# A change to a kernel

A Trainium2 kernel in raw Bass. Each change is traced through the code before it is run; then its result is given, and at the end why.

## The inputs

From the reference program:

~~~python
D_MODEL = 1024
BATCH = 1
SEQ = 512
DEPTH = 2
DEC_BATCH = 8
DEC_SEQ = 1
PAST_LEN = 2048
PAGE_SIZE = 128
N_A_LAYERS = DEPTH // 2
N_B_LAYERS = DEPTH - N_A_LAYERS
CHUNK = 128
SGU_WIDTH = 2 * D_MODEL
SGU_GROUPS = 8
SGU_GROUP_DIM = SGU_WIDTH // SGU_GROUPS
N_HEADS = 8
QK_NOPE = 128
QK_ROPE = 64
V_HEAD = 128
Q_LORA = D_MODEL // 2
KV_LORA = D_MODEL // 4
ROPE_THETA = 10000.0
Q_BLOCK = 128
ATTN_SCALE = (QK_NOPE + QK_ROPE) ** -0.5
D_FF = 11 * D_MODEL // 4
CONV_W = 3
EPS = 1e-6
kernel_name = "yoco_sgu_mla_convffn_step"
_drawn_inputs = setup_inputs
def setup_inputs(seed: int = 0) -> dict:
    key = jax.random.key(seed)
    ks = iter(jax.random.split(key, 40))
    f32 = jnp.float32
    def nrm(shape, scale):
        return jax.random.normal(next(ks), shape, f32) * scale
    def gain(shape):
        return 1.0 + 0.1 * jax.random.normal(next(ks), shape, f32)
    n_pages = PAST_LEN // PAGE_SIZE
    n_used = DEC_BATCH * n_pages
    n_pool = n_used + max(1, n_used // 4)
    page_table = jax.random.permutation(next(ks), n_pool)[:n_used].reshape(DEC_BATCH, n_pages).astype(jnp.int32)
    return {
        'x_prompt': nrm((BATCH, SEQ, D_MODEL), 1.0),
        'x_sample': nrm((DEC_BATCH, DEC_SEQ, D_MODEL), 1.0),
        'cache_ckv': nrm((n_pool, PAGE_SIZE, KV_LORA), 1.0),
        'cache_kr': nrm((n_pool, PAGE_SIZE, QK_ROPE), 1.0),
        'state_conv': nrm((DEPTH, DEC_BATCH, CONV_W - 1, 2 * D_FF), 1.0),
        'page_table': page_table,
        'pre_mix_g': gain((DEPTH, D_MODEL)),
        'post_mix_g': gain((DEPTH, D_MODEL)),
        'pre_ffn_g': gain((DEPTH, D_MODEL)),
        'post_ffn_g': gain((DEPTH, D_MODEL)),
        'w_in_a': nrm((N_A_LAYERS, D_MODEL, 2 * SGU_WIDTH), D_MODEL ** -0.5),
        'sgu_g': gain((N_A_LAYERS, SGU_WIDTH)),
        'w_s': nrm((N_A_LAYERS, SGU_GROUPS, CHUNK, CHUNK), CHUNK ** -0.5),
        'b_s': gain((N_A_LAYERS, SGU_GROUPS, CHUNK)),
        'w_out_a': nrm((N_A_LAYERS, SGU_WIDTH, D_MODEL), SGU_WIDTH ** -0.5),
        'kv_in_g': gain((D_MODEL,)),
        'w_dkv': nrm((D_MODEL, KV_LORA + QK_ROPE), D_MODEL ** -0.5),
        'kv_g': gain((KV_LORA,)),
        'w_uk': nrm((KV_LORA, N_HEADS, QK_NOPE), KV_LORA ** -0.5),
        'w_uv': nrm((KV_LORA, N_HEADS, V_HEAD), KV_LORA ** -0.5),
        'w_dq': nrm((N_B_LAYERS, D_MODEL, Q_LORA), D_MODEL ** -0.5),
        'q_g': gain((N_B_LAYERS, Q_LORA)),
        'w_uq': nrm((N_B_LAYERS, Q_LORA, N_HEADS * (QK_NOPE + QK_ROPE)), Q_LORA ** -0.5),
        'w_o': nrm((N_B_LAYERS, N_HEADS * V_HEAD, D_MODEL), (N_HEADS * V_HEAD) ** -0.5),
        'w_up': nrm((DEPTH, D_MODEL, 2 * D_FF), D_MODEL ** -0.5),
        'conv_w': nrm((DEPTH, CONV_W, 2 * D_FF), CONV_W ** -0.5),
        'conv_b': nrm((DEPTH, 2 * D_FF), 0.01),
        'w_down': nrm((DEPTH, D_FF, D_MODEL), D_FF ** -0.5),
    }
def setup_inputs(seed=0):
    import zlib
    import numpy as np
    out = dict(_drawn_inputs(seed))
    spreads = {}
    factors = {'conv_b': 4.62}
    for name, (base, spread) in spreads.items():
        noise = np.random.default_rng([zlib.crc32(name.encode()), seed]).standard_normal(out[name].shape)
        drawn = base * np.exp(spread * noise) if base else spread * noise
        out[name] = __import__('jax').numpy.asarray(drawn.astype(out[name].dtype))
    for name, factor in factors.items():
        out[name] = (out[name] * factor).astype(out[name].dtype)
    return out
~~~

## The kernel

This version passes the check below. Parts that the changes do not touch are left out, as marked.

~~~python
from contextlib import ExitStack
import numpy as np
import concourse.bass as bass
from concourse import mybir
ALU = mybir.AluOpType
ACT = mybir.ActivationFunctionType
F32 = mybir.dt.float32
F32R = mybir.dt.float32r
I32 = mybir.dt.int32
AX_X = mybir.AxisListType.X
P = 128
D = 1024
KD = D // P
SEQ, NS = 512, 8
T = SEQ + NS
HB = T // 2
DEPTH = 2
EPS = 1e-6
GW = 2048
KG = GW // P
GROUPS = 8
DFF = 2816
KF = DFF // P
NF = 2 * KF
H, NOPE, ROPE = 8, 128, 64
# ... lines 26 to 29 left out
SCALE = float(NOPE + ROPE) ** -0.5
# ... lines 31 to 46 left out
C_ST = C_CW + DEPTH * 3 * NF
C_END = C_ST + DEPTH * NS * 2 * NF
NBLK = (C_END + P - 1) // P
GROUPS_SQ = [("x0", KD, D), ("v", KG, GW), ("m_sgu", KD, D), ("x1", KD, D), ("m_ffn0", KD, D), ("x2", KD, D),
# ... lines 51 to 56 stand in the diff
        ("kv_g", 2), ("q_g", 4), ("conv_b", DEPTH * NF), ("conv_w", DEPTH * 3 * NF), ("state_conv", DEPTH * NS * 2 * NF)]
def pack_pieces():
    pieces, col = [], 0
    for name, rows in ROWS:
        r = 0
        while r < rows:
            n = min(rows - r, P - col % P)
# ... lines 64 to 104 left out
def trunk(nc, a, outs):
    ctx = ExitStack()
    with ctx:
# ... lines 108 to 125 left out
        xh, xl = sb("xh", [KD, T], F32R), sb("xl", [KD, T], F32R)
# ... lines 127 to 129 left out
        pt = sb("pt", [C_END])
        cst = sb("cst", [CONST_COLS])
        ones = sb("ones", [P])
# ... lines 133 to 135 left out
        sq, sqa, ut = sb("sq", [2, T]), sb("sqa", [T]), sb("ut", [2, T])
        arena = top[0]
        ident, perm = cst[:, 0:P], cst[:, P:2 * P]
# ... lines 139 to 149 left out
        xn, xs, _ = plan(arena, ("xn", [4, D], F32), ("xs", [D], F32))
        acth, actl, ab, cc, _ = plan(
# ... lines 152 to 154 left out
        pr, _ = plan(tmp_base + 3 * size([T]), ("pr", [T], F32))
        csn, _ = plan(tmp_base + 3 * size([T]), ("csn", [5, P], F32))
# ... lines 157 to 161 left out
        lat_h, lat_l, ckb, ckt, krt, uv, uk, qc, qh, ql, smp, pgt, cksn, small, _ = plan(
# ... lines 163 to 178 left out
        qn, qrr, qr, _ = plan(xg_base, ("qn", [H, T], F32), ("qrr", [4, T], F32), ("qr", [4, T], F32))
# ... lines 180 to 186 left out
        yn, _ = plan(arena, ("yn", [5, D], F32))
        psum = ctx.enter_context(nc.psum_tensor("psum", [P, 8, 512], F32))
        def S(name):
            return ctx.enter_context(nc.semaphore(name))
# ... lines 191 to 193 left out
        d_gate, d_bc, d_out, d_state, cv_sent = (S(n) for n in ("d_gate", "d_bc", "d_out", "d_state", "cv_sent"))
# ... lines 195 to 197 left out
        sq_done, sq_added, ss_done, ln_done, r_ready = S("sq_done"), S("sq_added"), S("ss_done"), S("ln_done"), S("r_ready")
        x_new, u_mul, xh_ready, xl_ready, xkh_ready, xkl_ready = (S(n) for n in (
# ... lines 200 to 203 left out
        evac_sgu, z_done, u_gelu, zs_ready, zT_done, vn_ready = (S(n) for n in (
# ... lines 205 to 208 left out
        evac_up, state_in, tails, conv_step, conv_done, gelu_done, prod_done, acth_ready, actl_ready = (S(n) for n in (
            "evac_up", "state_in", "tails", "conv_step", "conv_done", "gelu_done", "prod_done", "acth_ready", "actl_ready"))
        csT_done, csn_ready, csn_sent, m_ready = S("csT_done"), S("csn_ready"), S("csn_sent"), S("m_ready")
# ... lines 212 to 218 left out
        kv_done, kv_read_a, kv_read_v, nT_done, n_ready, n_sent = (S(n) for n in (
            "kv_done", "kv_read_a", "kv_read_v", "nT_done", "n_ready", "n_sent"))
        c_high, c_low, cT_done, kt_a, kt_v, sc_done = (S(n) for n in ("c_high", "c_low", "cT_done", "kt_a", "kt_v", "sc_done"))
        mx_done, mx_all, neg_ready, e_done, own_ready, tot_ready, rec_ready, foldr_ready, dg_ready = (S(n) for n in (
            "mx_done", "mx_all", "neg_ready", "e_done", "own_ready", "tot_ready", "rec_ready", "foldr_ready", "dg_ready"))
        idr_ready = S("idr_ready")
        okn_sent = [S(f"okn_sent{i}") for i in range(2)]
        pT_done, pts_h, pts_l, pv_done, osn_ready, olp_done, olT_ready, os_done, os_ready = (S(n) for n in (
            "pT_done", "pts_h", "pts_l", "pv_done", "osn_ready", "olp_done", "olT_ready", "os_done", "os_ready"))
# ... lines 228 to 234 stand in the diff
        def f32(ap):
            return ap.bitcast(F32)
        def halves(ap):
            return ap.rearrange("p (h t) -> p h t", h=2)
        def acc(slot):
            return psum[:, 2 * slot:2 * slot + 2, 0:HB]
        def st(k, g):
            return small[:, LAG * k + g % LAG:LAG * k + g % LAG + 1]
        def conv_rows(l, k):
            return C_CW + (l * 3 + k) * NF
# ... lines 245 to 260 stand in the diff
        def _(sp):
            def free(n):
                wait(sp, w_low, n - (STAGES - 1))
            def put(n, slot, src, k, cols=P, off=0):
                dst = ws[:, slot, off:off + k * cols].rearrange("p (k c) -> p k c", c=cols)
                sp.dma_start(dst, src.rearrange("(k p) c -> p k c", p=P)).then_inc(d_stage[slot], 16)
            sp.dma_start(cst[:, :], a["consts"]).then_inc(d_const, 16)
            for c in range(4):
                sp.dma_start(xn[:, c, :], a["x_prompt"][0, c * P:(c + 1) * P, :]).then_inc(d_x[c], 16)
            sp.dma_start(xs[0:NS, :], a["x_sample"][:, 0, :]).then_inc(d_xs, 16)
# ... lines 271 to 286 left out
            def mlp(l):
                up, down = a["w_up"][l], a["w_down"][l]
# ... lines 289 to 300 left out
            for t in range(3):
# ... lines 302 to 305 left out
                else:
                    for c in range(2):
                        dst = ws[:, n % STAGES, :].rearrange("p (k c) -> p k c", c=P)[:, :, c * ROPE:(c + 1) * ROPE]
                        sp.dma_start(dst, w_dkv[:, CL:CL + ROPE].rearrange("(k p) c -> p k c", p=P)).then_inc(
# ... lines 310 to 327 left out
            sp.wait_ge(d_pages, 16)
            for g in range(NG):
                if g < CN_SLOTS:
                    sp.wait_ge(w_low, U_O)
                else:
                    sp.wait_ge(c_low, g - CN_SLOTS + 1)
                for j in range(CH):
                    page = sp.value_load(pgt[0:1, g * CH + j:g * CH + j + 1], min_val=0, max_val=a["cache_ckv"].shape[0] - 1)
                    sp.dma_start(cn[:, g % CN_SLOTS, j, 0:CL], a["cache_ckv"][bass.ds(page, 1), :, :].rearrange(
                        "o p c -> (o p) c")).then_inc(d_cn[g % CN_SLOTS], 16)
                    sp.dma_start(cn[:, g % CN_SLOTS, j, CL:CL + ROPE], a["cache_kr"][bass.ds(page, 1), :, :].rearrange(
                        "o p c -> (o p) c")).then_inc(d_cn[g % CN_SLOTS], 16)
            sp.wait_ge(c_low, NG)
            sp.wait_ge(sc_done, NG)
            for t in range(KD):
                n = U_O + t
# ... lines 344 to 357 stand in the diff
            def mlp(l):
                def tile(i, u):
                    q = NF * l + 4 * i + u
                    f = (u % 2) * KF + 2 * i + u // 2
                    wait(pool, conv_done, q - 1)
                    st = pt[:, C_ST + l * NS * 2 * NF:C_ST + (l + 1) * NS * 2 * NF].rearrange(
                        "p (s k f) -> p s k f", s=NS, k=2)
                    dst = ab[:, u % 2, 2 + SEQ:].rearrange("p (s k) -> p s k", k=3)
                    pool.tensor_copy(dst[:, :, 0:2], st[:, :, :, bass.ds(f, 1)].rearrange("p s k o -> p s (k o)")).then_inc(state_in, 1)
                    pool.wait_ge(evac_up, q + 1)
                    pool.tensor_copy(cs[:, 0:2, bass.ds(f, 1)].rearrange("p k o -> p (k o)"), ab[:, u % 2, SEQ:SEQ + 2])
                    pool.tensor_copy(cs[:, 2:2 + NS, bass.ds(f, 1)].rearrange("p k o -> p (k o)"), dst[:, :, 2]).then_inc(tails, 1)
                if l == 0:
                    pool.wait_ge(pack_ready, 4)
                    pool.wait_ge(usl_ready, KG)
# ... lines 373 to 377 left out
                pool.wait_ge(x_new, KD * (1 + 2 * l))
# ... lines 379 to 385 left out
                pool.dma_start(outs["new_conv_prompt"][l, 0].rearrange("k (f c) -> (k f) c", c=P),
                               csn[0:2 * NF, 0, :]).then_inc(csn_sent, 16)
                for g in range(4):
                    for e in range(2):
                        pool.dma_start(outs["new_conv_sample"][l, 2 * g + e, 1].rearrange("(f c) -> f c", c=P),
                                       csn[e * NF:(e + 1) * NF, g + 1, :]).then_inc(csn_sent, 16)
# ... lines 392 to 419 left out
        def _(pe):
# ... lines 421 to 434 left out
            def two_units(n, rh, rl, ready):
                pe.wait_ge(w_low, n + 2)
                for k in range(KD):
                    for sem, v in ready:
                        pe.wait_ge(sem, v + k + 1)
                    for e in range(2):
                        mm = product(n + e, e, (n + e) % 2, k, k, rh, rl, k == 0, k == KD - 1)
                        if k == KD - 1:
# ... lines 443 to 452 stand in the diff
            def pack(g):
                for b in range(4 * g, min(4 * g + 4, NBLK)):
                    rows = min(P, C_END - b * P)
                    mm = pe.transpose(psum[:, 4 + g % 2, (b % 4) * P:(b % 4) * P + rows], pn[0:rows, b, :], ident[0:rows, 0:rows])
                mm.then_inc(packT_done, 1)
            pe.wait_ge(d_xs, 16)
            for t in range(KD):
# ... lines 460 to 466 left out
                pe.transpose(psum[:, 2 * (t % 2) + 1, 0:NS], xs[0:NS, t * P:(t + 1) * P], ident[0:NS, 0:NS]).then_inc(xT_done, 1)
# ... lines 468 to 474 left out
            for t in range(2, 4):
                pe.wait_ge(evac_sgu, t - 1)
                unit(U_V + t, t % 2, t % 2, range(KD), xh, xl, True, True)
            pe.wait_ge(d_pack1, PACK1)
            for g in range(1, 4):
                wait(pe, pack_ready, g - 1)
# ... lines 481 to 486 left out
            with pe.Fori(1, 4) as i:
                for u in range(4):
                    t = 4 * i + u
                    pe.wait_ge(evac_sgu, t - 1)
# ... lines 491 to 495 left out
            def gate_tile(i, u, first=False):
                j = 4 * i + u
                pe.wait_ge(zs_ready, j + 1)
                wait(pe, vn_ready, j)
# ... lines 500 to 503 left out
                pe.wait_ge(evac_sgu, U_U + j - 1)
                unit(U_U + j, u % 2, u % 2, range(KD), xh, xl, True, True)
                if first:
                    rms("v")
                    pe.wait_ge(r_ready, GI["v"] + 1)
# ... lines 509 to 512 left out
                wait(pe, mix_read, j)
# ... lines 514 to 524 left out
            pe.wait_ge(vs_ready, KG)
            wait(pe, vn_ready, KG)
            pe.wait_ge(mix_read, KG)
            pe.wait_ge(ln_done, GI["v"] + 1)
            for g in range(4):
                for c in range(4):
                    mm = pe.transpose(psum[0:NS, 4 + g, c * P:(c + 1) * P], vsn[:, 4 * g + c, :], ident)
                mm.then_inc(vsT_done, 1)
            def wo_tile(i, e, first=False):
                t = 2 * i + e
                wait(pe, m_ready, MB["m_sgu"] + t - 1)
# ... lines 536 to 543 stand in the diff
                    wo_tile(i, e)
            pe.wait_ge(cv_ready, 4)
            rms("m_sgu")
            def mlp(l):
                p = 1 + 2 * l
                par = U_UP[l] % 2
                pe.wait_ge(m_ready, MB["m_attn" if l else "m_sgu"] + KD)
                two_units(U_UP[l], xh, xl, [(xl_ready, KD * p)])
                rms("x1" if l == 0 else "x3")
                def up(i, u):
                    q = 4 * i + u
                    pe.wait_ge(evac_up, NF * l + q - 1)
# ... lines 556 to 558 left out
                with pe.Fori(1, NF // 4) as i:
# ... lines 560 to 563 left out
                def down(i, e, first=False):
                    t = 2 * i + e
                    if not first:
                        wait(pe, m_ready, MB[g] + t - 1)
# ... lines 568 to 575 stand in the diff
                                      cs[:, :, :].rearrange("p k f -> p (k f)")[:, b * 2 * NF:(b + 1) * 2 * NF], ident)
                mm.then_inc(csT_done, 1)
                down(0, 1, first=False)
                with pe.Fori(1, 4) as i:
                    for e in range(2):
                        down(i, e)
# ... lines 582 to 584 left out
            pe.wait_ge(m_ready, MB["m_ffn0"] + KD)
# ... lines 586 to 651 left out
            def new_rows(c):
                cols, t0, bank = (P, (c - 1) * P, 4 + c % 2) if c else (NS, SEQ, 4)
# ... lines 654 to 659 left out
            for s in range(NS):
                for c in range(3):
                    rows = P if c < 2 else ROPE
# ... lines 663 to 755 left out
            for g in range(16):
# ... lines 757 to 764 left out
                for c in range(KC):
                    if g < 8:
                        lw, r = uk[:, c, g * P:(g + 1) * P], ckt[:, c, 0:SEQ]
                    else:
                        tk, hf = (g - 8) // 2, g % 2
# ... lines 770 to 816 left out
            for t in range(KD):
                if t >= 2:
                    pe.wait_ge(m_ready, MB["m_attn"] + t - 1)
                unit(U_O + t, (U_O + t) % 2, t % 2, range(KD), xh, xl, True, True, ready=[(ol_ready, 0)] if t == 0 else None)
# ... lines 821 to 836 stand in the diff
                act.wait_ge(memset_done, 1)
            def split(n, slot4, slot2, stage_value):
                act.wait_ge(d_stage[slot4], stage_value)
                wait(act, mm_done, n - 1)
                act.activation(wh[:, slot2, :], ws[:, slot4, :], ACT.Copy).then_inc(w_high, 1)
# ... lines 842 to 848 left out
            def rms(name, dst):
                g = GI[name]
                act.activation(warm[:, :], ones[:, 0:1], ACT.Ln)
                act.wait_ge(ss_done, g + 1)
# ... lines 853 to 860 stand in the diff
                name = f"x{p}"
                for t in range(KD):
                    if p:
                        act.wait_ge(x_new, KD * (p - 1) + t + 1)
# ... lines 865 to 868 left out
                            act.wait_ge(pack_ready, 1)
                    if p == 2:
                        act.activation(xkh[:, t, :], x[:, t, :], ACT.Copy, scale=pt[:, G_KVIN + t:G_KVIN + t + 1]).then_inc(xkh_ready, 1)
# ... lines 872 to 880 stand in the diff
                act.activation(halves(m_dst), acc(slot), ACT.Copy).then_inc(m_ready, 1)
            for k, (src, r0, b, lo, n) in enumerate(PACK):
                act.dma_start(pn[lo:lo + n, b, :], rows_of(a[src] if len(a[src].shape) > 1 else a[src].rearrange("(o k) -> o k", o=1))[r0:r0 + n, :]).then_inc(
# ... lines 884 to 888 left out
            act.activation(pt[:, 0:512], psum[:, 4, :], ACT.Copy).then_inc(pack_ready, 1)
            for t in range(KD):
                act.wait_ge(xT_done, t + 1)
                act.activation(x[:, t, SEQ:T], psum[:, 2 * (t % 2) + 1, 0:NS], ACT.Copy).then_inc(xin_s, 1)
            split(0, 0, 0, staged(0))
            split(1, 1, 1, staged(1))
# ... lines 895 to 901 stand in the diff
                fixed_wait()
                act.wait_ge(z_done, j + 1)
                act.activation(sq[:, u % 2, :], zv[:, bass.ds(j, 1), :].rearrange("p o t -> p (o t)"), ACT.Square).then_inc(sq_done, 1)
            for u in range(4):
# ... lines 906 to 908 left out
                value_tile(0, u)
            for g in range(1, 4):
                act.wait_ge(packT_done, g + 1)
                n = min(512, C_END - 512 * g)
                act.activation(pt[:, 512 * g:512 * g + n], psum[:, 4 + g % 2, 0:n], ACT.Copy).then_inc(pack_ready, 1)
# ... lines 914 to 917 left out
            def gate_tile(i, u, first=False):
                j = 4 * i + u
                if first:
# ... lines 921 to 923 left out
                    act.activation(rn[:, 0:4], psum[:, 5, :].rearrange("p (c t) -> p c t", c=4)[:, :, 0], ACT.Copy).then_inc(rn_ready, 1)
                    act.wait_ge(rn_ready, 1)
                act.wait_ge(zT_done, j + 1)
                wait(act, mix_done, j)
# ... lines 928 to 932 left out
                act.wait_ge(evac_sgu, KG + j + 1)
                wait(act, us_prod, j)
# ... lines 935 to 937 left out
                act.activation(ush[:, bass.ds(j, 1), :].rearrange("p o t -> p (o t)"), sq[:, 0, :], ACT.Copy).then_inc(ush_ready, 1)
# ... lines 939 to 944 left out
            def wo(i):
                for e in range(2):
                    t = 2 * i + e
                    last = isinstance(t, int) and t == KD - 1
                    ahead(U_WO, 4, i, 2 * e)
                    if not last:
                        ahead(U_WO, 4, i, 2 * e + 1)
                    act.wait_ge(mm_done, U_WO + 2 * t + 2)
                    raw("m_sgu", t, e, m_raw[:, t, :] if isinstance(t, int) else m_raw[:, bass.ds(t, 1), :].rearrange("p o t -> p (o t)"))
                    if last:
                        ahead(U_WO, 4, i, 2 * e + 1)
            with act.Fori(0, 3) as i:
                wo(i)
            wo(3)
            rms("m_sgu", r2)
            update(1)
            def mlp(l):
                def high_product(j):
                    act.wait_ge(prod_done, KF * l + j + 1)
                    fixed_wait()
                    act.activation(acth[:, bass.ds(j, 1), :].rearrange("p o t -> p (o t)"), pr[:, :], ACT.Copy).then_inc(acth_ready, 1)
                def tile(i, u, first=False):
# ... lines 967 to 970 left out
                    if u % 2 == 0:
                        if not first:
                            high_product(j - 1)
                        act.wait_ge(conv_done, NF * l + q + 1)
# ... lines 975 to 982 left out
                def down(i, e, guard=False):
                    t = 2 * i + e
                    last = isinstance(t, int) and t == KD - 1
                    for w in range(3 if last else 4):
                        if guard:
                            ahead_static(U_DN[l] + 4 * t + w)
                        else:
                            ahead(U_DN[l], 8, i, 4 * e + w)
                    act.wait_ge(mm_done, U_DN[l] + 4 * t + 4)
                    raw(g, t, e, m_raw[:, bass.ds(t, 1), :].rearrange("p o t -> p (o t)") if not isinstance(t, int) else m_raw[:, t, :])
                    if last:
                        ahead_static(U_DN[l] + 4 * t + 3)
# ... lines 995 to 997 left out
                act.activation(csn[0:2 * NF, 4, :], psum[0:2 * NF, 7, 0:P], ACT.Copy).then_inc(csn_ready, 1)
# ... lines 999 to 1002 left out
                for e in range(2):
                    down(3, e, guard=True)
# ... lines 1005 to 1008 left out
            rms("x2", r1)
            for t in range(KC):
# ... lines 1011 to 1016 stand in the diff
            for t in range(KQ):
                act.wait_ge(evac_dq, t + 1)
                square(cqr[:, t, :], "cq", t, t % 2)
                act.activation(cqh[:, t, :], cqr[:, t, :], ACT.Copy, scale=pt[:, G_Q + t:G_Q + t + 1]).then_inc(cqh_ready, 1)
# ... lines 1021 to 1027 left out
            for g in range(4):
# ... lines 1029 to 1031 left out
                act.activation(ukt[:, 2 * g:2 * g + 2, :].rearrange("p a b -> p (a b)"), psum[:, 4 + g, :], ACT.Copy).then_inc(ukt_ready, 1)
            def new_rows(c):
# ... lines 1034 to 1036 left out
                if c:
                    act.activation(okn[:, (c - 1) % 2, :], psum[:, 4 + c % 2, 0:320], ACT.Copy).then_inc(n_ready, 1)
                else:
                    act.activation(cksn[0:NS, :], psum[0:NS, 4, 0:320], ACT.Copy).then_inc(n_ready, 1)
            act.wait_ge(evac_uq, 12)
            act.activation(ident_r[:, :], ident, ACT.Copy).then_inc(idr_ready, 1)
# ... lines 1043 to 1046 left out
            act.activation(qh[ROPE:P, 2, :], qc[0:ROPE, 2, :], ACT.Copy).then_inc(qh_ready, 1)
            act.wait_ge(ckb_done, 1)
            act.activation(ckb[0:H, :, :].rearrange("p a b -> p (a b)"), psum[0:H, 0:4, :].rearrange("p a b -> p (a b)"), ACT.Copy).then_inc(ckb_ready, 1)
            act.activation(pts[:, :, H:32], cst[:, 0:NPG * (32 - H)].rearrange("p (a b) -> p a b", a=NPG), ACT.Copy, scale=0.0)
            def high(g):
# ... lines 1052 to 1058 left out
                act.activation(kr2[:, g % 2, :, 0:ROPE], src[:, :, CL:CL + ROPE], ACT.Copy).then_inc(c_high, 1)
# ... lines 1060 to 1064 left out
            def exps(s):
# ... lines 1066 to 1071 left out
                act.activation(smp[0:H, 5 * NS + 5 * s + 4:5 * NS + 5 * s + 5], smp[0:H, 5 * s + 4:5 * s + 5], ACT.Exp, bias=neg,
                               scale=SCALE).then_inc(own_ready, 1)
# ... lines 1074 to 1077 left out
            for g in range(NG + 4):
# ... lines 1079 to 1092 left out
                if s and c == 3:
                    act.wait_ge(pv_done, s)
                    wait(act, olp_done, s - 1)
                    act.activation(osn[0:PW, :], psum[0:PW, 7, CL:2 * CL], ACT.Copy).then_inc(osn_ready, 1)
# ... lines 1097 to 1100 left out
            for g in range(1, 16, 2):
                act.wait_ge(kv_done, g + 1)
                dst = kn[:, g, :] if g < 8 else v[:, (g - 8) // 2, 512:1024]
                act.activation(dst, psum[:, 4 + g % 4, :], ACT.Copy).then_inc(kv_read_a, 1)
            for c in range(1, 5):
                new_rows(c)
            def turned(g):
                h, b = g // 4, g % 4
                act.wait_ge(ppT_done, g + 1)
                wait(act, ov_done, h - 1)
                act.activation(ppt[:, h % 2, 0:b + 1, b * P:(b + 1) * P], psum[:, 4 + g % 2, 0:(b + 1) * P].rearrange("p (j t) -> p j t", t=P),
                               ACT.Copy).then_inc(ppt_ready, 1)
# ... lines 1113 to 1124 left out
            for h in range(H):
# ... lines 1126 to 1129 left out
                act.activation(xh[:, h, :], o[:, h, :], ACT.Copy).then_inc(oh_ready, 1)
# ... lines 1131 to 1133 left out
                act.wait_ge(mm_done, U_O + t + 1)
                raw("m_attn", t, t % 2, m_attn[:, t, :])
            ahead_static(U_O + KD - 1)
# ... lines 1137 to 1146 stand in the diff
                dve.wait_ge(w_high, n + 1)
                dve.tensor_tensor(wl[:, slot2, :], ws[:, slot4, :], f32(wh[:, slot2, :]), ALU.subtract).then_inc(w_low, 1)
            def ahead(base, per, i, u):
# ... lines 1150 to 1161 left out
            def low_mix(p, t):
                dve.wait_ge(xh_ready, KD * p + t + 1)
                dve.scalar_tensor_tensor(out=xl[:, t, :], in0=x[:, t, :], scalar=pt[:, PRE[p] + t:PRE[p] + t + 1], in1=f32(xh[:, t, :]),
                                         op0=ALU.mult, op1=ALU.subtract).then_inc(xl_ready, 1)
            def update(p, m):
                dve.wait_ge(r_ready, GI[["", "m_sgu", "m_ffn0", "m_attn", "m_ffn1"][p]] + 1)
                if p % 2 == 0:
                    dve.wait_ge(csn_sent, 16 * 9 * (p // 2))
                for t in range(KD):
                    k = KD * (p - 1) + t
                    wait(dve, x_new, k - 1)
                    dve.scalar_tensor_tensor(out=ut[:, t % 2, :], in0=m[:, t, :], scalar=pt[:, POST[p] + t:POST[p] + t + 1], in1=r2[:, :],
                                             op0=ALU.mult, op1=ALU.mult).then_inc(u_mul, 1)
                    dve.wait_ge(u_mul, k + 1)
                    dve.tensor_tensor(x[:, t, :], x[:, t, :], ut[:, t % 2, :], ALU.add).then_inc(x_new, 1)
                    if p < 4 and t:
# ... lines 1178 to 1186 stand in the diff
                dve.wait_ge(xT_done, t + 1)
                dve.tensor_copy(x[:, t, 0:SEQ], psum[:, 2 * (t % 2), :]).then_inc(xin_v, 1)
            split(0, 0, 0)
# ... lines 1190 to 1193 left out
            def value_tile(i, u, first=False):
                j = 4 * i + u
                ahead(U_V, 4, i, u)
                dve.wait_ge(mm_done, U_V + j + 1)
                if first:
                    dve.wait_ge(r_ready, 1)
                wait(dve, z_done, j - 1)
                dve.tensor_tensor(halves(ut[:, u % 2, :]), acc(u % 2), halves(r1[:, :]), ALU.mult).then_inc(evac_sgu, 1)
                add_squares(dve, "v", j, u % 2)
            for u in range(4):
                value_tile(0, u, first=(u == 0))
            dve.wait_ge(gT_done, 1)
            dve.wait_ge(d_const, 16)
# ... lines 1207 to 1215 stand in the diff
            def gate_tile(i, u, first=False, last=False):
                j, g = 4 * i + u, 2 * i + u // 2
                if not last:
# ... lines 1219 to 1221 left out
                if first:
                    dve.wait_ge(r_ready, GI["v"] + 1)
                dve.scalar_tensor_tensor(out=vsn[:, bass.ds(j, 1), :].rearrange("p o t -> p (o t)"),
                                         in0=zv[:, bass.ds(j, 1), SEQ:T].rearrange("p o t -> p (o t)"), scalar=pt[:, bass.ds(G_SGU + j, 1)],
                                         in1=r2[:, SEQ:T], op0=ALU.mult, op1=ALU.mult).then_inc(vs_ready, 1)
                dve.wait_ge(mm_done, U_U + j + 1)
                wait(dve, u_gelu, j)
                dve.tensor_tensor(halves(ut[:, 0, :]), acc(u % 2), halves(r1[:, :]), ALU.mult).then_inc(evac_sgu, 1)
                dve.wait_ge(vs_ready, j + 1)
                wait(dve, us_prod, j)
# ... lines 1232 to 1235 left out
                dve.scalar_tensor_tensor(out=sT[:, 0:SEQ].rearrange("p (c t) -> p c t", c=4), in0=psum[:, 5, :].rearrange("p (c t) -> p c t", c=4),
                                         scalar=pt[:, bass.ds(G_SGU + j, 1)], in1=bias, op0=ALU.mult, op1=ALU.add).then_inc(mix_read, 1)
                dve.wait_ge(mix_read, j + 1)
                dve.wait_ge(u_gelu, j + 1)
                wait(dve, usl_ready, j)
                dve.tensor_tensor(sq[:, 0, :], sT[:, :], ut[:, 1, :], ALU.mult).then_inc(us_prod, 1)
# ... lines 1242 to 1258 left out
            def wo(i):
                for e in range(2):
                    t = 2 * i + e
                    last = isinstance(t, int) and t == KD - 1
                    ahead(U_WO, 4, i, 2 * e)
                    if not last:
                        ahead(U_WO, 4, i, 2 * e + 1)
                    add_squares(dve, "m_sgu", t, e)
                    if last:
                        ahead(U_WO, 4, i, 2 * e + 1)
# ... lines 1269 to 1273 left out
            def mlp(l):
# ... lines 1275 to 1279 left out
                def tile(i, u, first=False):
# ... lines 1281 to 1315 left out
                    if b:
                        dve.wait_ge(gelu_done, J + 1)
                        dve.wait_ge(conv_done, Q + 1)
                        wait(dve, actl_ready, J)
                        wait(dve, acth_ready, J)
                        dve.tensor_tensor(pr[:, 0:SEQ], cc[:, 0, 0:SEQ], cc[:, 1, 0:SEQ], ALU.mult)
                        smp = [cc[:, e, SEQ:].rearrange("p (s k) -> p s k", k=3)[:, :, 2] for e in range(2)]
                        dve.tensor_tensor(pr[:, SEQ:T], smp[0], smp[1], ALU.mult).then_inc(prod_done, 1)
# ... lines 1324 to 1330 left out
                def down(i, e, guard=False):
                    t = 2 * i + e
                    last = isinstance(t, int) and t == KD - 1
                    for w in range(3 if last else 4):
                        if guard:
                            ahead_static(U_DN[l] + 4 * t + w)
                        else:
                            ahead(U_DN[l], 8, i, 4 * e + w)
                    add_squares(dve, g, t, e)
                    if last:
                        ahead_static(U_DN[l] + 4 * t + 3)
# ... lines 1342 to 1346 left out
                for e in range(2):
                    down(3, e, guard=True)
# ... lines 1349 to 1351 left out
            dve.wait_ge(r_ready, GI["x2"] + 1)
            for t in range(KC):
                dve.wait_ge(mm_done, U_KV + t + 1)
                dve.tensor_tensor(halves(kvr[:, t, :]), acc(t), halves(r1[:, :]), ALU.mult).then_inc(evac_kv, 1)
# ... lines 1356 to 1361 stand in the diff
            ahead_static(U_DQ)
            dve.wait_ge(r_ready, GI["kv"] + 1)
            for t in range(KC):
                dve.scalar_tensor_tensor(out=ckt[:, t, :], in0=kvr[:, t, :], scalar=pt[:, G_KV + t:G_KV + t + 1], in1=r2[:, :],
# ... lines 1366 to 1375 left out
            def rotate(dst, raw_, rot, tmp, done, step, n):
# ... lines 1377 to 1380 left out
                dve.tensor_tensor(dst, dst, tmp, ALU.add).then_inc(step, 1)
            rotate(krt[:, :], krr[:, :], psum[:, 4:6, 0:HB], ut[:, 0, :], rotk_done, rotk_step, 0)
            dve.wait_ge(r_ready, GI["cq"] + 1)
# ... lines 1384 to 1392 left out
            for t in range(4):
                dve.wait_ge(evac_uq, 12)
                wait(dve, rotq_step, 2 * t - 2)
# ... lines 1396 to 1405 left out
            dve.tensor_copy(pick[0:NS, :, :], ident[0:NS, 0:NS].rearrange("p (s o) -> p s o", o=1).to_broadcast([NS, NS, H])).then_inc(pick_ready, 1)
# ... lines 1407 to 1431 left out
            for g in range(NG + 4):
# ... lines 1433 to 1453 left out
                if s and c == 1:
# ... lines 1455 to 1462 left out
                    wait(dve, olp_done, s - 1)
# ... lines 1464 to 1471 left out
            dve.tensor_copy(o[:, :, SEQ:T], psum[:, 0, 0:64].rearrange("p (h s) -> p h s", h=H)).then_inc(os_ready, 1)
# ... lines 1473 to 1476 left out
            for g in range(4 * H + 5):
                if g < 4 * H:
# ... lines 1479 to 1481 left out
                    dve.tensor_tensor(psum[:, g % 4, b * P:n], psum[:, g % 4, b * P:n], cmask, ALU.add).then_inc(s_masked, 1)
# ... lines 1483 to 1494 left out
                if g >= 8 and g % 4 == 0:
                    h = g // 4 - 2
                    dve.wait_ge(ov_done, h + 1)
                    dve.tensor_copy(o[:, h, 0:SEQ], psum[:, 6 + h % 2, :]).then_inc(o_ready, 1)
            for h in range(H):
                dve.wait_ge(oh_ready, h + 1)
                dve.wait_ge(o_ready, h + 1)
                dve.tensor_tensor(xl[:, h, :], o[:, h, :], f32(xh[:, h, :]), ALU.subtract).then_inc(ol_ready, 1)
# ... lines 1503 to 1505 left out
                add_squares(dve, "m_attn", t, t % 2)
            ahead_static(U_O + KD - 1)
# ... lines 1508 to 1517 stand in the diff
_OUTS = [("y_prompt", (1, SEQ, D)), ("y_sample", (NS, 1, D)), ("new_ckv_prompt", (1, SEQ, CL)), ("new_kr_prompt", (1, SEQ, ROPE)),
         ("new_conv_prompt", (DEPTH, 1, 2, 2 * DFF)), ("new_ckv_sample", (NS, 1, CL)), ("new_kr_sample", (NS, 1, ROPE)),
         ("new_conv_sample", (DEPTH, NS, 2, 2 * DFF)), ("new_chunkv_sample", (1, NS, 1, GW))]
def kernel(**inputs):
# ... lines 1522 to 1524 left out
    arrays, a, outs = {}, {}, {}
# ... lines 1526 to 1529 left out
    for name, shape in _OUTS:
        outs[name] = nc.dram_tensor(f"out_{name}", shape, F32, kind="ExternalOutput").ap()
# ... lines 1532 to 1534 left out
~~~

## The check

Each version is built for the chip and then run in the instruction-level simulator with its race detector on. The run must end, and the outputs must be finite and agree with the reference within bounds. A version can fail by a data race, a semaphore race, a deadlock, NaN or inf, wrong values, a read of memory that it has not written, or a refusal by the build. The simulator fills memory that was never written with NaN and refuses most reads of bytes that still belong to an earlier tile. The race detector takes semaphore waits and drains, with what follows from them, as order. Queue order serves between TensorE's matmuls and transposes, except in the row-tile case below; on another engine it does not order a compute instruction's write after an earlier compute instruction's read, whatever the distance. It also counts as data races, when nothing orders them, two engines on one PSUM bank and 32-partition quadrant, reads included; two matmuls from different row tiles of one tiling mode into one bank and quadrant; and two Pool instructions in which different Q7 cores both read or both write the same 16 partitions, the cores being counted from each operand's start partition. A wait on an engine's compute instruction covers its earlier compute instructions. Most reads of SBUF or PSUM bytes last written under another tensor's name are refused, padding included.

## Change 1, to the kernel above

~~~diff
--- before.py
+++ after.py
@@ -51,6 +51,7 @@
              ("kv", KC, CL), ("cq", KQ, QL), ("m_attn", KD, D), ("x3", KD, D), ("m_ffn1", KD, D)]
 GI = {n: i for i, (n, _, _) in enumerate(GROUPS_SQ)}
 MB = {"m_sgu": 0, "m_ffn0": KD, "m_attn": 2 * KD, "m_ffn1": 3 * KD}
+SQA = {n: sum(c - 2 for _, c, _ in GROUPS_SQ[:i]) for i, (n, _, _) in enumerate(GROUPS_SQ)}
 SQB = {n: sum(c for _, c, _ in GROUPS_SQ[:i]) for i, (n, _, _) in enumerate(GROUPS_SQ)}
 CONST_COLS = 4 * P + 2 * T + NS
 ROWS = [("pre_mix_g", 16), ("post_mix_g", 16), ("pre_ffn_g", 16), ("post_ffn_g", 16), ("sgu_g", 16), ("kv_in_g", 8),
@@ -228,7 +229,7 @@
         s_done, s_masked, s_max, s_neg, p_exp, p_rec, p_norm, ppT_done, ppt_ready, ov_done, o_ready = (S(n) for n in (
             "s_done", "s_masked", "s_max", "s_neg", "p_exp", "p_rec", "p_norm", "ppT_done", "ppt_ready", "ov_done", "o_ready"))
         oh_ready, ol_ready, uq_half = S("oh_ready"), S("ol_ready"), S("uq_half")
-        yT_done, y_ready_v, y_ready_a = S("yT_done"), S("y_ready_v"), S("y_ready_a")
+        yT_done, y_ready, ys_ready = S("yT_done"), S("y_ready"), S("ys_ready")
         def wait(eng, sem, value):
             if not isinstance(value, int) or value > 0:
                 eng.wait_ge(sem, value)
@@ -245,16 +246,15 @@
         POST = [None, G_POSTMIX, G_POSTFFN, G_POSTMIX + KD, G_POSTFFN + KD]
         PRE = [G_PREMIX, G_PREFFN, G_PREMIX + KD, G_PREFFN + KD, None]
         def add_squares(eng, name, t, slot):
-            n = SQB[name] + t
-            if isinstance(t, int) and t == 0:
+            n = GROUPS_SQ[GI[name]][1]
+            if isinstance(t, int) and (t == 0 or t == n - 1):
                 return
-            eng.wait_ge(sq_done, n + 1)
+            eng.wait_ge(sq_done, SQB[name] + t + 1)
+            wait(eng, sq_added, SQA[name] + t - 1)
             if isinstance(t, int) and t == 1:
-                wait(eng, sq_added, SQB[name])
                 wait(eng, ss_done, GI[name])
-                eng.tensor_tensor(sqa[:, :], sq[:, 0, :], sq[:, 1, :], ALU.add).then_inc(sq_added, 2)
+                eng.tensor_tensor(sqa[:, :], sq[:, 0, :], sq[:, 1, :], ALU.add).then_inc(sq_added, 1)
             else:
-                eng.wait_ge(sq_added, n)
                 eng.tensor_tensor(sqa[:, :], sqa[:, :], sq[:, slot, :], ALU.add).then_inc(sq_added, 1)
         block = ctx.enter_context(nc.Block())
         @block.sync
@@ -344,14 +344,13 @@
                 free(n)
                 put(n, n % STAGES, w_o[:, t * P:(t + 1) * P], KD)
             mlp(1)
-            for c in range(5):
-                sp.wait_ge(y_ready_v, c + 1)
-                sp.wait_ge(y_ready_a, c + 1)
-                if c < 4:
-                    sp.dma_start(outs["y_prompt"][0, c * P:(c + 1) * P, :], yn[:, c, :]).then_inc(d_out, 16)
-                else:
-                    sp.dma_start(outs["y_sample"][:, 0, :], yn[0:NS, c, :]).then_inc(d_out, 16)
-            sp.wait_ge(d_out, 16 * 5)
+            for hf in range(2):
+                sp.wait_ge(y_ready, 4 * hf + 4)
+                cols = slice(hf * 512, (hf + 1) * 512)
+                sp.dma_start(outs["y_prompt"][0, :, cols].rearrange("(c p) f -> p c f", p=P), yn[:, 0:4, cols]).then_inc(d_out, 16)
+                sp.wait_ge(ys_ready, hf + 1)
+                sp.dma_start(outs["y_sample"][:, 0, cols], yn[0:NS, 4, cols]).then_inc(d_out, 16)
+            sp.wait_ge(d_out, 16 * 4)
         @block.gpsimd
         def _(pool):
             pool.dma_start(outs["new_conv_sample"][:, :, 0, :], a["state_conv"][:, :, 1, :]).then_inc(d_state, 16)
@@ -443,10 +442,17 @@
                             mm.then_inc(mm_done, 1)
             def rms(name):
                 g = GI[name]
-                pe.wait_ge(sq_added, SQB[name] + GROUPS_SQ[g][1])
+                n = GROUPS_SQ[g][1]
+                wait(pe, sq_added, SQA[name] + n - 2)
+                if n == 2:
+                    pe.wait_ge(sq_done, SQB[name] + 1)
+                before = sqa[:, :] if n > 2 else sq[:, 0, :]
                 wait(pe, ln_done, g)
                 for b in range(2):
-                    mm = pe.matmul(psum[:, 6 + b, 0:HB], ones[:, :], sqa[:, b * HB:(b + 1) * HB], start=True, stop=True)
+                    pe.matmul(psum[:, 6 + b, 0:HB], ones[:, :], before[:, b * HB:(b + 1) * HB], start=True, stop=False)
+                pe.wait_ge(sq_done, SQB[name] + n)
+                for b in range(2):
+                    mm = pe.matmul(psum[:, 6 + b, 0:HB], ones[:, :], sq[:, 1, b * HB:(b + 1) * HB], start=False, stop=True)
                 mm.then_inc(ss_done, 1)
             pe.wait_ge(d_const, 16)
             pe.wait_ge(memset_done, 1)
@@ -536,8 +542,9 @@
                 for half in range(2):
                     unit(U_WO + 2 * t + half, half, e, range(half * KD, (half + 1) * KD), ush, usl, half == 0, half == 1,
                          ready=[(usl_ready, 0)] if first else None)
+            pe.wait_ge(evac_sgu, 2 * KG - 1)
+            wo_tile(0, 0, first=True)
             pe.wait_ge(evac_sgu, 2 * KG)
-            wo_tile(0, 0, first=True)
             wo_tile(0, 1)
             with pe.Fori(1, 4) as i:
                 for e in range(2):
@@ -568,8 +575,9 @@
                     for w, (k0, kc) in enumerate(DN_SPLIT):
                         unit(U_DN[l] + 4 * t + w, (pd + w) % 2, e, range(k0, k0 + kc), acth, actl, w == 0, w == 3,
                              ready=[(actl_ready, KF * l)] if first else None)
+                pe.wait_ge(evac_up, NF * (l + 1) - 1)
+                down(0, 0, first=True)
                 pe.wait_ge(evac_up, NF * (l + 1))
-                down(0, 0, first=True)
                 pe.wait_ge(tails, NF * (l + 1))
                 for b in range(5):
                     mm = pe.transpose(psum[0:2 * NF, 6 + b // 4, (b % 4) * P:(b % 4 + 1) * P],
@@ -821,16 +829,14 @@
             pe.wait_ge(o_ready, H)
             rms("m_attn")
             mlp(1)
-            for c in range(5):
-                cols = P if c < 4 else NS
-                if c == 0:
-                    pe.wait_ge(x_new, 4 * KD)
-                if c >= 2:
-                    pe.wait_ge(y_ready_v, c - 1)
-                    pe.wait_ge(y_ready_a, c - 1)
-                for t in range(KD):
-                    mm = pe.transpose(psum[0:cols, 2 * (c % 2) + t // 4, (t % 4) * P:(t % 4 + 1) * P], x[:, t, c * P:c * P + cols], ident)
-                mm.then_inc(yT_done, 1)
+            pe.wait_ge(m_ready, 4 * KD)
+            for t in range(KD):
+                pe.wait_ge(x_new, 3 * KD + t + 1)
+                if t >= 4:
+                    pe.wait_ge(y_ready, t - 3)
+                for c in range(4):
+                    pe.transpose(psum[:, t % 4, c * P:(c + 1) * P], x[:, t, c * P:(c + 1) * P], ident)
+                pe.transpose(psum[0:NS, 4 + t // 4, (t % 4) * P:(t % 4 + 1) * P], x[:, t, SEQ:T], ident).then_inc(yT_done, 1)
         @block.scalar
         def _(act):
             def fixed_wait():
@@ -853,8 +859,13 @@
                 act.activation(halves(dst[:, :]), psum[:, 6:8, 0:HB], ACT.Ln, bias=eps[:, 0:1], scale=1.0 / GROUPS_SQ[g][2]).then_inc(ln_done, 1)
                 act.wait_ge(ln_done, g + 1)
                 act.activation(dst[:, :], dst[:, :], ACT.Exp, scale=-0.5).then_inc(r_ready, 1)
+            def sq_slot_free(name, t):
+                if isinstance(t, int) and t < 2:
+                    wait(act, ss_done, GI[name])
+                else:
+                    act.wait_ge(sq_added, SQA[name] + (1 if isinstance(t, int) and t == 2 else t - 2))
             def square(src, name, t, slot):
-                wait(act, sq_added, SQB[name] + t - 1)
+                sq_slot_free(name, t)
                 out = sq[:, slot, :]
                 act.activation(halves(out) if len(src.shape) == 3 else out, src, ACT.Square).then_inc(sq_done, 1)
             def update(p):
@@ -872,9 +883,6 @@
                     else:
                         act.activation(xh[:, t, :], x[:, t, :], ACT.Copy, scale=pt[:, PRE[p] + t:PRE[p] + t + 1]).then_inc(xh_ready, 1)
                     square(x[:, t, :], name, t, t % 2)
-                if p == 2:
-                    for t in range(KD):
-                        act.activation(xh[:, t, :], x[:, t, :], ACT.Copy, scale=pt[:, PRE[p] + t:PRE[p] + t + 1]).then_inc(xh_ready, 1)
             def raw(name, t, slot, m_dst):
                 square(acc(slot), name, t, slot % 2)
                 fixed_wait()
@@ -895,7 +903,7 @@
             update(0)
             def value_tile(i, u):
                 j = 4 * i + u
-                wait(act, sq_added, SQB["v"] + j - 1)
+                sq_slot_free("v", j)
                 act.wait_ge(evac_sgu, j + 1)
                 fixed_wait()
                 act.activation(zv[:, bass.ds(j, 1), :].rearrange("p o t -> p (o t)"), ut[:, u % 2, :], ACT.Gelu).then_inc(z_done, 1)
@@ -1011,6 +1019,8 @@
                 act.wait_ge(evac_kv, t + 1)
                 square(kvr[:, t, :], "kv", t, t % 2)
             ahead_static(U_KV + 1)
+            for t in range(KD):
+                act.activation(xh[:, t, :], x[:, t, :], ACT.Copy, scale=pt[:, PRE[2] + t:PRE[2] + t + 1]).then_inc(xh_ready, 1)
             ahead_static(U_KV + 2)
             ahead_static(U_DQ)
             rms("kv", r2)
@@ -1137,10 +1147,11 @@
             rms("m_attn", r2)
             update(3)
             mlp(1)
-            for c in range(5):
-                rows = P if c < 4 else NS
-                act.wait_ge(yT_done, c + 1)
-                act.activation(yn[0:rows, c, 512:1024], psum[0:rows, 2 * (c % 2) + 1, :], ACT.Copy).then_inc(y_ready_a, 1)
+            for t in range(KD):
+                act.wait_ge(yT_done, t + 1)
+                act.activation(yn[:, 0:4, t * P:(t + 1) * P], psum[:, t % 4, :].rearrange("p (c f) -> p c f", c=4), ACT.Copy).then_inc(y_ready, 1)
+                if t % 4 == 3:
+                    act.activation(yn[0:NS, 4, (t - 3) * P:(t + 1) * P], psum[0:NS, 4 + t // 4, :], ACT.Copy).then_inc(ys_ready, 1)
         @block.vector
         def _(dve):
             def split(n, slot4, slot2):
@@ -1178,9 +1189,6 @@
                         low(p, t - 1)
                 if p < 4:
                     low(p, KD - 1)
-                if p == 2:
-                    for t in range(KD):
-                        low_mix(p, t)
             dve.memset(ones[:, :], 1.0)
             dve.memset(eps[:, :], EPS).then_inc(memset_done, 1)
             for t in range(KD):
@@ -1207,9 +1215,11 @@
             for g in range(GROUPS):
                 mm = dve.tensor_tensor(wmt[:, g, :], psum[:, 6 + g // 4, (g % 4) * P:(g % 4 + 1) * P], keep, ALU.mult)
             mm.then_inc(wm_ready, 1)
-            with dve.Fori(1, 4) as i:
+            with dve.Fori(1, 3) as i:
                 for u in range(4):
                     value_tile(i, u)
+            for u in range(4):
+                value_tile(3, u)
             dve.wait_ge(z_done, KG)
             dve.tensor_copy(zs[:, :], zv[:, 0, :]).then_inc(zs_ready, 1)
             dve.wait_ge(d_bc, 32)
@@ -1356,6 +1366,8 @@
             for t in range(KC):
                 add_squares(dve, "kv", t, t % 2)
             ahead_static(U_KV + 1)
+            for t in range(KD):
+                low_mix(2, t)
             dve.wait_ge(mm_done, U_KV + 3)
             dve.tensor_tensor(halves(krr[:, :]), acc(0), halves(r1[:, :]), ALU.mult).then_inc(evac_kv, 1)
             ahead_static(U_KV + 2)
@@ -1508,10 +1520,6 @@
             update(3, m_attn)
             mlp(1)
             update(4, m_raw)
-            for c in range(5):
-                rows = P if c < 4 else NS
-                dve.wait_ge(yT_done, c + 1)
-                dve.tensor_copy(yn[0:rows, c, 0:512], psum[0:rows, 2 * (c % 2), :]).then_inc(y_ready_v, 1)
 _INS = ["x_prompt", "x_sample", "cache_ckv", "cache_kr", "state_conv", "page_table", "pre_mix_g", "post_mix_g", "pre_ffn_g",
         "post_ffn_g", "w_in_a", "sgu_g", "w_s", "b_s", "w_out_a", "kv_in_g", "w_dkv", "kv_g", "w_uk", "w_uv", "w_dq", "q_g",
         "w_uq", "w_o", "w_up", "conv_w", "conv_b", "w_down"]
~~~

### Trace

1. Hunks in order.
- `SQA` added: per-group offsets for `sq_added`, two fewer per group.
- `y_ready_v`, `y_ready_a` become `y_ready`, `ys_ready`.
- `add_squares` skips the last tile as well; `sq_added` rises by 1 per add.
- SP output DMAs go by column halves.
- PE `rms` accumulates `before` and then `sq[:, 1]` in banks 6 and 7.
- `wo_tile(0, 0)` and `down(0, 0)` start one evacuation earlier.
- PE output transposes go per t: banks 0-3 for the prompt, 4-5 for the sample.
- Act gains `sq_slot_free`; `square` and `value_tile` use it.
- The p == 2 `xh` copies move after the kv squares, and `low_mix` likewise.
- Act alone evacuates `yn`. DVE `value_tile(3, u)` is unrolled.

2. Counting. `SQA` is x0: 0, v: 6, m_sgu: 20, x1: 26. A group of n does adds t = 1..n-2. For x0, t=1 raises `sq_added` to 1 and t=6 raises it to 6. Before add t the code waits `SQA + t - 1`: 0, 1, ..., 5. After add t the count is `SQA + t`. Symbolic tiles cannot include the last one in "v", since j = 12..15 are now Python ints. The counts agree.

3. `rms`. With n=8 PE waits `sq_added` SQA+6 and multiplies `sqa`, then waits `sq_done` SQB+8 and adds `sq[:, 1]`; t=7 sits in slot 1 since n is even in every group. With n=2 (kv), `sqa` is bypassed and `sq[:, 0]` is used after `sq_done` SQB+1. The two starts go to different banks, 6 and 7, so by the Trainium skill's PSUM page neither `first_mm` clears the other's bits; the second pair accumulates on columns already set. The arithmetic holds.

4. Does the next group overwrite `sqa` or `sq` too early? Add t=1 keeps `wait(eng, ss_done, GI[name])`, and static squares with t < 2 wait the same value. That covers PE's reads of `sqa` and `sq[:, 1]`, and through PE's `sq_added` wait the earlier DVE adds. Static tiles close here.

5. Slot reuse for t >= 2. Square t overwrites the slot of t-2. Square t-2 is read by add t-2, after which the count is SQA+t-2; but tile 0 has no add of its own and is read by add t=1, so t=2 needs SQA+1. The code says so: `(1 if isinstance(t, int) and t == 2 else t - 2)`. That exception holds only for a Python int. Is t=2 ever symbolic?
- "v" on Act: `value_tile(0, u)` is static over j = 0..3, so j=2 takes the exception.
- m_sgu on Act: `with act.Fori(0, 3) as i:` then `wo(i)`, with `t = 2 * i + e`. Every t from 0 to 5 is symbolic; only `wo(3)` is static.

6. Running that Act loop. For t=0 the wait is `sq_added` >= 18 and for t=1 it is >= 19, both met already, with no `ss_done` wait. These two close otherwise: `act.wait_ge(mm_done, U_WO + 2 * t + 2)` follows PE units that need `usl_ready`, behind the gate's uses of `sq[:, 0]`, and Act itself passed `ss_done` in its rms "v". For t=2 (i=1, e=0) the wait is `sq_added` >= 20+0 = 20, the total left by "v". Add t=1 of m_sgu raises it only to 21. The square of t=2 writes `sq[:, 0, :]`, which add t=1 reads in `sqa = sq[:, 0] + sq[:, 1]`. The old form waited SQB+1 and the add raised the count to SQB+2, so it had held this order.

7. Can another wait supply it? Act at t=2 waits `mm_done` U_WO+6, that is units U_WO+4 and U_WO+5. Those need their `w_low`. In DVE's `wo`, each tile but the last calls `ahead(U_WO, 4, i, 2 * e)` and `2 * e + 1` before `add_squares`. The `ahead` body is left out, but the opening `split(0)`, `split(1)` plus `wait(act, mm_done, n - 1)` for a two-slot buffer show that it prepares the unit two on. So at t=1 DVE makes units 4 and 5 before issuing add t=1. A wait on those `w_low` increments covers only earlier DVE work, not the add. PE's `m_ready` wait for tile 2 leads back to Act. Act's own splits of units 6 and 7 at t=2 wait `mm_done` U_WO+5 and U_WO+6, and their stage DMAs wait older `w_low` values. `raw` adds only `fixed_wait`, a constant semaphore. Nothing orders DVE's read of `sq[:, 0]` before Act's write.

8. Is DVE's t=1 add really issued? In `add_squares` the start form needs an int t == 1, so DVE's first pair must be static (its loop header is left out); it waits `sq_done` SQB+2 and reads both slots. The read exists.

9. The mlp `down` groups. Four units per tile mean the last two units of tile 2 are split after add t=1, so `mm_done` there covers the add even if t is symbolic. The same defect does not surface there.

10. Output. PE waits `x_new` 24+t+1, and bank t%4 is reused at t=4 after `y_ready` 1. Sample transposes fill bank 4 for t=0..3, and Act reads it after `yT_done` 4 while PE moves to bank 5, so no bank is shared. `m_ready` 4*KD covers Act's last reads of `acc`. SP's half 0 waits `y_ready` 4 and `ys_ready` 1; the final `d_out` is 64. Act now writes `yn` while DVE still reads later `m_raw` tiles; the plan lines placing `m_raw` are left out, so nothing is concluded.

11. The moved `xh` and `low_mix`. `low_mix` waits `xh_ready` KD*2+t+1; Act's copies need no later DVE work, so no cycle forms. The earlier `wo_tile(0, 0)` and `down(0, 0)` use accumulator slot 0, whose last reader is evacuation 2*KG-1 or NF*(l+1)-1, the value waited for.

12. Forecast. Counts, sums and liveness hold. The gap is the symbolic t=2 in m_sgu, where Act may overwrite `sq[:, 0]` without order against DVE's add t=1. The missing edge is there on every schedule and for these two engines the detector takes only waits and drains, with what follows from them, as order, so a data race is expected first, ahead of any effect on values.

Verdict before the run: it fails with a data race (chance of passing: 8 in 100).

### Result

The version failed with a data race.

~~~text
RaceCondition: Single-core race (core 0)
WRITE(sq_62) without proper synchronization with prior op READ(sq_62) which is DVE instruction #217, but this WRITE is only synchronized with DVE instructions through #216.
Prior Instruction I-13014 : DVE TensorTensor wait:S[ss_done]>=2 out=[dt.float32@sqa_63_set:[[520, 128], [1, 520]]] in=[dt.float32@sq_62_set:[[1040, 128], [1, 520]], dt.float32@sq_62_set+520:[[1040, 128], [1, 520]]] op=AluOpType.add  update:S[sq_added]++1
Current Instruction I-10764 : ACT Activation wait:S[sq_added]>=R[Activation_tmp_10761] out=[dt.float32@sq_62_set:[[1040, 128], [1, 520]]] in=[dt.float32@psum_set:[[4096, 128], [512, 2], [1, 260]], 0, 1, 0] func=ActivationFunctionType.Square  update:S[sq_done]++1
~~~

## Trying a fix

Steps 5 to 7 found it: ACT's Square with the register wait on `sq_added` is the symbolic m_sgu t=2, held to 20; DVE #217, gated by `ss_done` >= 2, is add t=1. Symbolic tiles need `t - 1`, which also serves `down` in `mlp`.

~~~diff
--- before.py
+++ after.py
@@ -864,5 +864,5 @@
                     wait(act, ss_done, GI[name])
                 else:
-                    act.wait_ge(sq_added, SQA[name] + (1 if isinstance(t, int) and t == 2 else t - 2))
+                    act.wait_ge(sq_added, SQA[name] + (t - 2 if isinstance(t, int) and t > 2 else t - 1))
             def square(src, name, t, slot):
                 sq_slot_free(name, t)
~~~

At m_sgu t=2 Act now waits for 21, the count after add t=1, so DVE has read `sq[:, 0, :]`. Symbolic squares otherwise wait for add t-1, whose `sq_done` input and earlier splits Act has already supplied; no cycle forms. In "v", t=15 asks for the group's 14 adds and no more. The remaining risk is a hidden fault in the output, where `yn` may overlap a live `m_raw`. Chance of passing: 82 in 100.

The patched version passed the check.

The run confirms that waiting for add t=1 closes the race; the patched version was not run on a chip. It is a cure with more order than needed: "Symbolic tiles need `t - 1`" holds for t=2 only, as from t=3 on `t - 2` is enough. Given up is the overlap of m_sgu's symbolic Squares from t=3 on with add t-1; in "v" Act's wait on `evac_sgu` already covers that add. `down` and the forecast's splits rest on left-out lines.

## Why change 1 failed

A wait on a count protects a slot only if its value is not reached before the add that reads that slot, and tile 0 has no add of its own: add t=1 reads it. The starting kernel waited `SQB[name] + t - 1`, and its first add incremented by 2, which covered tile 0's slot. The result on a chip could be wrong: the Trainium skill's overview calls unsynchronised access to one memory a real hazard, and an early write would spoil the sum of squares.

The trace in hindsight. The forecast was right, by the real cause. Step 6 decided it by running the symbolic loop, and step 7 ruled out the other waits.

The message confirms step 8: the first pair was static, though its loop header is left out. Step 7 rested on the unprinted body of `ahead`; "only synchronized with DVE instructions through #216" bears out its result. Step 10 left open `yn` against DVE's `m_raw` reads; the patched version keeps those lines, so the check has no objection there. Step 11's earlier `wo_tile(0, 0)`, `down(0, 0)` and moved copies pass unchanged too.

To carry over. When a special case in a semaphore wait is chosen by `isinstance(t, int)`, run each caller's loop and see whether that index arrives as a register; if it does, recount the general wait for it against the last reader of the slot.
